# A change to a kernel

A Trainium2 kernel in raw Bass. Each change is traced through the code before it is run; then its result is given, and at the end why.

## The inputs

From the reference program:

~~~python
D_MODEL = 1024
BATCH = 1
SEQ = 256
DEPTH = 2
DEC_BATCH = 8
DEC_SEQ = 8
PAST_LEN = 1024
PAGE_SIZE = 128
H_A = 4
DK_A = 64
DV_A = 128
RET_CHUNK = 128
H_B = 4
DH_B = 64
DIL_PATTERNS = ((128, 1), (512, 4), (2048, 16))
WIN_MAX = 2048
H_C = 4
DQK_C = 32
DV_C = 64
H_X = 4
DH_X = D_MODEL // H_X
N_MEM = 256
D_FF = 2816
N_BUCKETS = 32
MAX_DISTANCE = 128
BLOCK = 128
ROPE_BASE = 10000.0
LN_EPS = 1e-5
RMS_EPS = 1e-6
NEG_INF = -1e30
DEEPNORM_ALPHA = (2 * DEPTH) ** 0.25
DEEPNORM_BETA = (8 * DEPTH) ** -0.25
IN_SPLITS = (H_A * DK_A, H_A * DK_A, H_A * DV_A, H_A * DV_A, H_B * DH_B, H_B * DH_B, H_B * DH_B, H_C * 2 * DQK_C, H_C * 2 * DQK_C, H_C * DV_C)
D_IN = sum(IN_SPLITS)
D_MIX = H_A * DV_A + H_B * DH_B + H_C * DV_C
kernel_name = "hybrid_ret_dilated_diff_step"
~~~

The reference program's inputs, by name, type and shape:

~~~text
x_prompt: float32 [1, 256, 1024]
x_sample: float32 [8, 8, 1024]
mem_prompt: float32 [1, 256, 1024]
cache_diff_k: float32 [80, 2, 128, 4, 64]
cache_diff_v: float32 [80, 2, 128, 4, 64]
cache_win_k: float32 [8, 2, 1024, 4, 64]
cache_win_v: float32 [8, 2, 1024, 4, 64]
state_ret: float32 [8, 2, 4, 64, 128]
cache_mem_k: float32 [8, 2, 256, 4, 256]
cache_mem_v: float32 [8, 2, 256, 4, 256]
page_table: int32 [8, 8]
w_in: float32 [2, 1024, 3072]
w_out: float32 [2, 1024, 1024]
diff_lambda: float32 [2, 4, 32]
diff_subln_g: float32 [2, 64]
rel_bias: float32 [32, 8]
w_xq: float32 [2, 1024, 1024]
w_xk: float32 [2, 1024, 1024]
w_xv: float32 [2, 1024, 1024]
w_xo: float32 [2, 1024, 1024]
ffn1_in: float32 [2, 1024, 5632]
ffn1_out: float32 [2, 2816, 1024]
ffn2_in: float32 [2, 1024, 5632]
ffn2_out: float32 [2, 2816, 1024]
ln_g: float32 [2, 4, 1024]
ln_b: float32 [2, 4, 1024]
~~~

## The kernel

This version passes the check below. Parts that the changes do not touch are left out, as marked.

~~~python
import math
from contextlib import ExitStack
import numpy as np
# ... lines 4 to 9 stand in the diff
AX = mybir.AxisListType
P = 128
D = 1024
KD = D // P
SEQ, DB, DT = 256, 8, 8
NS = DB * DT
T = SEQ + NS
L = 2
PAST, PAGE = 1024, 128
NPG = PAST // PAGE
F = 2816
NF = F // P
HX = 4
NH = 2 * HX
NBUCKET = 32
# ... lines 25 to 27 left out
ALPHA = (2 * L) ** 0.25
LN_EPS, RMS_EPS = 1e-5, 1e-6
NEG = -1e30
LOW = -3.0e38
XSCALE = 256.0 ** -0.5
RING = 4
# ... lines 34 to 39 stand in the diff
ITEMS = MIXER + CROSS
NI = len(ITEMS)
# ... lines 42 to 48 stand in the diff
    def __init__(self, sem, per_layer, first=0):
        self.sem, self.per_layer, self.first = sem, per_layer, first
    def upto(self, layer, n):
        return layer * self.per_layer + (self.first + n)
def view(ap, dims):
    ap = ap[:]
    return bass.AP(ap.tensor, ap.offset, [list(ap.ap[0])] + [list(d) for d in dims])
def build(nc, a, o):
    ctx = ExitStack()
    with ctx:
        def sb(name, shape, dt=F32):
            return ctx.enter_context(nc.sbuf_tensor(name, shape, dt))
        def sem(name):
            return ctx.enter_context(nc.semaphore(name))
# ... lines 63 to 77 stand in the diff
        bias_dd = sb("bias_dd", [P, PAST])
        bias_dn = sb("bias_dn", [P, 4, NS])
        bias_wd = sb("bias_wd", [64, WK])
# ... lines 81 to 89 left out
        gate = sb("gate", [P, 2, T])
        params = sb("params", [P, L, 130])
        cur = sb("cur", [P, 130])
        subg = sb("subg", [P, L, 64])
        curg = sb("curg", [P, 64])
        stat = sb("stat", [P, 2, 16])
        small = sb("small", [P, 64])
        bn = sb("bn", [P, 3, 2, 6])
        mean_var = sb("mean_var", [P, 3, 2])
# ... lines 99 to 104 stand in the diff
        memT = hflat[:, 0:2048].rearrange("p (a b) -> p a b", a=KD)
        mkT = hflat[:, 2048:4096].rearrange("p (a b) -> p a b", a=KD)
        mvt = hflat[:, 4096:6144].rearrange("p (a b) -> p a b", a=2)
# ... lines 108 to 110 left out
        qc = tflat[:, 0:2048].rearrange("p (c b r) -> p c b r", c=KD, b=DB)
# ... lines 112 to 136 left out
        lamv = hflat[:, 6320:6320 + 256].rearrange("p (l v d) -> p l v d", l=L, v=4)
# ... lines 138 to 140 left out
        w_ready = [signal(f"w_ready{i}", 16 * SLOTS // RING) for i in range(RING)]
        w_used = signal("w_used", SLOTS, RING)
        k_ready = [signal(f"k_ready{i}", 16 * (4 * NPG + 8)) for i in range(2)]
        v_ready = [signal(f"v_ready{i}", 16 * (4 * NPG + 8)) for i in range(2)]
        const_in = sem("const_in")
        hank_in = sem("hank_in")
        brow_out = sem("brow_out")
        set_pe, set_act, set_dve = sem("set_pe"), sem("set_act"), sem("set_dve")
        dve_step = signal("dve_step", DVE_STEPS)
        own_set = sem("own_set")
# ... lines 151 to 156 stand in the diff
        tok_psum = signal("tok_psum", 8)
        var_done = signal("var_done", 4)
        sd_done = signal("sd_done", 4)
# ... lines 160 to 163 left out
        x_act = signal("x_act", 16, 1)
        x_dve = signal("x_dve", 16, 1)
        fm_psum = signal("fm_psum", 4)
        fm_done = signal("fm_done", 8)
        tm_psum = signal("tm_psum", 8)
# ... lines 169 to 181 stand in the diff
        rt_dve = signal("rt_dve", 2)
        k_decayed = signal("k_decayed", 1)
# ... lines 184 to 206 left out
        out_st = signal("out_st", 32)
# ... lines 208 to 213 left out
        passed = {e: sem(f"passed_{e}") for e in ("sp", "pe", "dve")}
        def wait_apart(eng, name, awaited, value):
            eng.wait_ge(awaited, value)
            eng.sem_inc(passed[name], 1)
        block = ctx.enter_context(nc.Block())
        CONSTS = [(xT[:], "x"), (decay[:], "decay"), (decay_s[:], "decay_s"), (qdec[:], "qdec"),
# ... lines 220 to 224 left out
        def _(sp):
            for dst, name in CONSTS:
                sp.dma_start(dst, a[name]).then_inc(const_in, 16)
            for dst, name, n in ((lamv, "diff_lambda", L * 128), (subg, "diff_subln_g", L * 64)):
                sp.dma_start(view(dst, [[1, n]]), bass.AP(a[name].tensor, 0, [[0, P], [1, n]])).then_inc(const_in, 16)
# ... lines 230 to 232 left out
            for h in range(NH):
                src = bass.AP(a["brow"].tensor, h * NU + OFF - 255, [[1, P], [1, 256]])
                sp.dma_start(hank[:, h, :], src).then_inc(hank_in, 16)
            for h in range(HX):
                for dst, h0 in ((hank_w, 0), (hank_d, HX)):
                    src = bass.AP(a["brow"].tensor, (h0 + h) * NU, [[1, DT], [1, 1032]])
                    sp.dma_start(dst[DT * h:DT * h + DT, :], src).then_inc(hank_in, 16)
            sp.wait_ge(const_in, 16 * (len(CONSTS) + 2))
            with sp.Fori(0, L) as l:
                def page_numbers(g):
                    return [nc.values_load_multi_w_load_instructions(
                        pt[0:1, bass.ds(g * (2 * NPG) + b2 * NPG, NPG)], [mybir.EngineType.SP],
                        min_val=0, max_val=a["dk"].shape[0] - 1)[1] for b2 in range(2)]
                def pages(numbers, what, ready, slot0):
                    for b2 in range(2):
                        for pg in range(NPG):
# ... lines 249 to 258 stand in the diff
                    for b2 in range(2):
                        src = a[name][bass.ds(l, 1), bass.ds(g * 2 + b2, 1)].rearrange("a b p c -> (a b p) c")
                        sp.dma_start(cache[:, slot0 + b2, 0:n], src).then_inc(ready[b2].sem, 16)
                def win_keys(g):
                    pair("wk", s_psum, 4, g, k_ready, 0, 2 * WK)
                def win_values(g):
                    pair("wv", o_psum, 4, g, v_ready, 2, 2 * WK)
                def cross_keys(g, before):
# ... lines 267 to 276 stand in the diff
                             view(fm[:, 2, 0:1], [[4 * T, 2], [1, 2 * T]])).then_inc(out_prj.sem, 16)
                sp.dma_start(o["tm"][bass.ds(l, 1)].rearrange("a p g c -> (a p) g c"),
                             view(tmat(0, P, 0, 1536, 1), [[2048, 3], [1, 512]])).then_inc(out_prj.sem, 16)
                for g in range(1, 4):
                    numbers.append(page_numbers(g))
                    diff_keys(numbers[g], g)
                    if g > 1:
                        diff_values(numbers[g - 1], g - 1)
                win_keys(0)
                diff_values(numbers[3], 3)
# ... lines 287 to 292 left out
                wait_apart(sp, "sp", st_act.sem, st_act.upto(l, 1))
                sp.dma_start(layer_of(o["s_pro"], l), view(s_pro, [[1, 512]])).then_inc(out_st.sem, 16)
                sp.wait_ge(st_dve.sem, st_dve.upto(l, 4))
                sp.dma_start(layer_of(o["s_dec"], l), view(s_dec, [[1, 2048]])).then_inc(out_st.sem, 16)
# ... lines 297 to 299 left out
                cross_keys(1, len(MIXER))
                with sp.Fori(2, 4) as g:
                    cross_keys(g, len(MIXER))
                    cross_values(g - 1, len(MIXER))
                cross_values(3, len(MIXER))
                sp.wait_ge(mk_act.sem, mk_act.upto(l, 8))
# ... lines 306 to 317 stand in the diff
            with pool.Fori(0, L) as l:
                def load(name, r, at, idx):
                    n = a[name].shape[2]
                    pool.wait_ge(w_used.sem, w_used.upto(l, 1 - RING) + at)
                    pool.dma_start(ring[:, r, 0:n],
                                   a[name][bass.ds(l * (a[name].shape[0] // L) + idx, 1)].rearrange("a p c -> (a p) c")
                                   ).then_inc(w_ready[r].sem, 16)
                pos, index = 0, {"w16": 0, "w11": 0}
                for name, count in SEGMENTS:
                    whole = count // RING * RING
                    with pool.Fori(0, whole // RING) as turn:
                        i = turn * RING
                        for j in range(RING):
                            load(name, (pos + j) % RING, i + (pos + j), i + (index[name] + j))
                    for j in range(whole, count):
                        load(name, (pos + j) % RING, pos + j, index[name] + j)
                    pos += count
                    index[name] += count
        @block.tensor
        def _(pe):
            mm = nc.tensor.matmul
# ... lines 339 to 346 stand in the diff
                last = mm(ps[0:NH, i, 0:w], rel, onehot[:, 512 * i:512 * i + w], start=True, stop=True)
            last.then_inc(set_pe, 1)
            pe.wait_ge(hank_in, 16 * (NH + 2 * HX))
            for h in range(NH):
                last = mm(ps[:, 3 + h // 2, 256 * (h % 2):256 * (h % 2) + 256], selJ, hank[:, h, :],
                          start=True, stop=True)
            last.then_inc(set_pe, 1)
            mm(ps[:, 0, :], sel_d, hank_d[:, 0:512], start=True, stop=True)
            mm(ps[:, 1, :], sel_d, hank_d[:, 512:1024], start=True, stop=True)
            mm(ps[:, 2, 0:DT], sel_d, hank_d[:, 1024:1032], start=True, stop=True).then_inc(set_pe, 1)
            pe.wait_ge(set_dve, 4)
            mm(ps[0:64, 0, 0:256], sel_w, hank_w[:, 0:512].rearrange("p (a c) -> p a c", c=16)[:, :, 0:8],
               start=True, stop=True)
            mm(ps[0:64, 1, :], sel_w, hank_w[:, 512:1024], start=True, stop=True)
            mm(ps[0:64, 2, 0:DT], sel_w, hank_w[:, 1024:1032], start=True, stop=True).then_inc(set_pe, 1)
            pe.wait_ge(set_dve, 5)
            with pe.Fori(0, L) as l:
                def slot(pos, add=0):
                    r = w_ready[pos % RING]
                    pe.wait_ge(r.sem, r.upto(l, 16 * (pos // RING + 1)) + add)
                    return ring[:, pos % RING, :]
# ... lines 368 to 381 stand in the diff
                        i = turn * RING
                        for j in range(RING):
                            chunk(j, i)
                    for j in range(whole, NF):
                        chunk(j, 0)
                    pe.wait_ge(gate_done.sem, gate_done.upto(l, NF * (u + 1)))
                def back_to_tokens(u, m):
                    pe.wait_ge(res_done.sem, res_done.upto(l, 8 * u + m + 1))
                    for g in range(3):
                        w = min(P, T - P * g)
# ... lines 392 to 406 stand in the diff
                    back_to_tokens(u, KD - 1)
                def chunks(pos0, src, n, free, even):
                    for m in range(KD):
                        if m % 2 == 0:
                            w = slot(pos0 + m // 2)
                        free(m)
                        for k in range(KD):
                            last = mm(ps[:, m % 2, 0:n], w[:, ((m % 2) * KD + k) * P:((m % 2) * KD + k + 1) * P],
                                      src[:, k, :], start=(k == 0), stop=(k == KD - 1))
                        last.then_inc((w_used if m % 2 else even).sem, 1)
                        yield m
                def project(u, pos0):
# ... lines 419 to 421 left out
                    for m in chunks(pos0, xT, T, free, out_psum):
                        if m:
                            back_to_tokens(u, m - 1)
                    back_to_tokens(u, KD - 1)
# ... lines 426 to 436 left out
                def projections():
# ... lines 438 to 442 left out
                    for n in range(4):
                        for g in range(3):
# ... lines 445 to 452 left out
                            for k in range(KD):
# ... lines 454 to 458 left out
                                if g == 2 and k % 4 == 3:
                                    last.then_inc(w_used.sem, 1)
                            if g < 2:
                                last.then_inc(tm_psum.sem, 1)
                def memory():
# ... lines 464 to 469 left out
                    for n in range(2):
                        for g in range(2):
# ... lines 472 to 475 left out
                            for k in range(KD):
# ... lines 477 to 481 left out
                                if g == 1 and k % 4 == 3:
                                    last.then_inc(w_used.sem, 1)
# ... lines 484 to 490 left out
                def scores(i, first):
# ... lines 492 to 535 left out
                    last.then_inc(s_psum.sem, 1)
# ... lines 537 to 565 left out
                def values(i, first):
# ... lines 567 to 571 left out
                    if kind in ("diff_dec", "win_dec"):
                        nk, rows, w, col, v0 = (8, 128, 32, 64, 256) if kind == "diff_dec" else (6, 64, 16, 32, 0)
                        cache_in(v_ready, n if kind == "diff_dec" else 4 + n)
                        for hp in range(2):
                            for b2 in range(2):
                                at = w * (2 * hp + b2)
# ... lines 578 to 611 left out
                    last.then_inc(o_psum.sem, 1)
# ... lines 613 to 619 left out
                def retention():
                    pe.wait_ge(o_done.sem, o_done.upto(l, len(MIXER)))
# ... lines 622 to 645 left out
                    for h in range(HX):
# ... lines 647 to 649 left out
                        t, at = aT[h % 2], P * h
# ... lines 651 to 661 left out
                    for h in range(HX):
                        at = P * h
# ... lines 664 to 668 left out
                    for h in range(HX):
                        for g in range(2):
                            last = mm(ps[0:64, 0, P * h:P * h + P], kd[:, g, h, :], tmat(0, P, g, 512 + P * h, P),
                                      start=(g == 0), stop=(g == 1))
                    last.then_inc(st_psum.sem, 1)
                    for g, bank in enumerate((1, 4, 5, 2)):
                        for h in range(HX):
                            last = mm(ps[:, bank, P * h:P * h + P],
                                      view(kx[:, h, 2 * g, 0:1], [[1, P]]), tmat(0, NS, 2, 512 + P * h, P),
# ... lines 678 to 684 left out
                    for i, c in enumerate((0, 1, 2, 3, 6, 7)):
                        if i >= 2:
                            pe.wait_ge(y_act.sem, y_act.upto(l, i - 1))
                        for g in range(3):
                            w = min(P, T - P * g)
                            col = P * min(i, 5)
# ... lines 691 to 699 stand in the diff
                pe.wait_ge(fm_done.sem, fm_done.upto(l, 8))
                pe.wait_ge(tm_act.sem, tm_act.upto(l, 3))
                pe.wait_ge(tm_dve.sem, tm_dve.upto(l, 9))
                pe.wait_ge(q_built.sem, q_built.upto(l, 1))
                attention(0, len(MIXER))
                retention()
                project(1, POS_MIX + 12)
                memory()
                back_to_features(1)
                x_ready(2)
# ... lines 710 to 712 left out
                for _ in chunks(POS_MIX + 24, xT, T, free, qx_psum):
                    pass
                pe.wait_ge(qx_act.sem, qx_act.upto(l, 8))
                attention(len(MIXER), NI)
# ... lines 717 to 725 stand in the diff
            fn = nc.scalar.activation
# ... lines 727 to 745 stand in the diff
                    act.wait_ge(par_done.sem, par_done.upto(l, u + 1))
                    fn(tok[:, 1, :], banks(4, 0, P, 1024), ACT.Identity, bias=lnst[:, 1, 2:3],
# ... lines 748 to 757 stand in the diff
                            act.wait_ge(w_used.sem, w_used.upto(l, POS_MIX + 16 + m // 2 + 1))
                        else:
                            act.wait_ge(mk_psum.sem, mk_psum.upto(l, m // 2 + 1))
                        fn(mkT[:, m, :], ps[:, m % 2, 0:256], ACT.Copy).then_inc(mk_act.sem, 1)
                def exponentials(i):
# ... lines 763 to 769 left out
                    for j, (r0, r1, at, w) in enumerate(parts):
                        cross = kind[:5] == "cross"
                        src = banks(b0, r0, r1, 512)[:, at:at + w] if cross else p[r0:r1, at:at + w]
                        last = fn(p[r0:r1, at:at + w], src, ACT.Exp, bias=st[r0:r1, 4 + j:5 + j],
                                  scale=XSCALE if cross else 1.0, accum_out=st[r0:r1, 8 + j:9 + j])
                    last.then_inc(e_done.sem, 1)
                def copies(i):
                    kind, n = ITEMS[i]
                    t = pT[i % 2]
                    for b in range(BATCHES[i]):
                        act.wait_ge(t_psum.sem, t_psum.upto(l, BEFORE[i] + b + 1))
                        if kind == "diff_dec":
                            last = (fn(t[:, 512 * b:512 * b + 512], ps[:, 6, :], ACT.Copy) if b < 2 else
                                    fn(t[0:NS, 1024:1152], ps[0:NS, 6, 0:P], ACT.Copy))
                        elif kind == "win_dec":
                            fn(t[:, 0:384], ps[:, 6, 0:384], ACT.Copy)
                            last = fn(t[0:NS, 384:448], ps[0:NS, 6, 384:448], ACT.Copy)
                        else:
                            w = {"cross_dec": 128, "cross_pro": 512}.get(kind, 384)
                            last = fn(t[:, 0:w], ps[:, 6, 0:w], ACT.Copy)
                        last.then_inc(t_done.sem, 1)
                def attention(first, end):
                    exponentials(first)
                    for i in range(first, end):
# ... lines 794 to 800 stand in the diff
                        act.wait_ge(w_used.sem, w_used.upto(l, POS_MIX + m // 2 + 1))
                    else:
                        act.wait_ge(fm_psum.sem, fm_psum.upto(l, m // 2 + 1))
                    scale = {0: 64 ** -0.5, 2: 32 ** -0.5}.get(m // 2, 1.0)
                    fn(fm[:, m, :], ps[:, m % 2, 0:T], ACT.Copy, scale=scale).then_inc(fm_done.sem, 1)
                for g in range(3):
                    if g < 2:
                        act.wait_ge(tm_psum.sem, tm_psum.upto(l, 4 + g + 1))
                    else:
                        act.wait_ge(w_used.sem, w_used.upto(l, POS_MIX + 4 + 6))
                    w = min(P, T - P * g)
                    fn(tmat(0, w, g, 1024, 512), ps[0:w, 2 + (6 + g) % 2, :], ACT.Silu).then_inc(tm_act.sem, 1)
                attention(0, len(MIXER))
                for b, dst, scale in ((0, qTp, 1.0), (1, kTp, 0.125)):
                    act.wait_ge(rt_psum.sem, rt_psum.upto(l, b + 1))
                    fn(view(dst, [[1, 512]]), ps[:, b, :], ACT.Copy, scale=scale).then_inc(rt_act.sem, 1)
                for g, bank in ((0, 6), (1, 7), (2, 3)):
                    act.wait_ge(ro_psum.sem, ro_psum.upto(l, 1 if g < 2 else 2))
                    w = min(P, T - P * g)
                    for h in range(HX):
                        last = fn(ytok[0:w, g, P * h:P * h + P], ps[0:w, bank, P * h:P * h + P], ACT.Square,
# ... lines 822 to 824 left out
                fn(view(s_pro, [[1, 512]]), ps[0:64, 0, :], ACT.Copy).then_inc(st_act.sem, 1)
                act.wait_ge(rss_done.sem, rss_done.upto(l, 1))
                fn(small[:, 24:48], small[:, 0:24], ACT.Sqrt).then_inc(rsd_done.sem, 1)
                for i, c in enumerate((0, 1, 2, 3, 6, 7)):
                    act.wait_ge(y_psum.sem, y_psum.upto(l, i + 1))
                    fn(xT[:, c, :], ps[:, i % 2, 0:T], ACT.Copy).then_inc(y_act.sem, 1)
                norm(1, mk_copies)
                act.wait_ge(qc_zero.sem, qc_zero.upto(l, 1))
                for m in range(KD):
                    if m % 2:
                        act.wait_ge(w_used.sem, w_used.upto(l, POS_MIX + 24 + m // 2 + 1))
                    else:
                        act.wait_ge(qx_psum.sem, qx_psum.upto(l, m // 2 + 1))
                    fn(qxT[:, m, :], ps[:, m % 2, 0:SEQ], ACT.Copy)
# ... lines 839 to 846 stand in the diff
            V = nc.vector
            dve.sem_inc(x_dve.sem, 1)
            dve.sem_inc(gate_done.sem, 2)
# ... lines 850 to 860 left out
            dve.wait_ge(const_in, 16 * (len(CONSTS) + 2))
            V.tensor_scalar(yT[:], xT[:], ALPHA, None, ALU.mult)
            dve.wait_ge(set_pe, 1)
            V.tensor_tensor(brow, banks(0, 0, NH, NU), counts, ALU.add).then_inc(set_dve, 1)
            lv = lamv[:, :, :, :]
            own_step(V.tensor_tensor(lamt.rearrange("p (l v d) -> p l v d", l=L, v=2), lv[:, :, 0::2, :], lv[:, :, 1::2, :],
                                     ALU.mult))
            V.tensor_reduce(small[:, 0:4], lamt.rearrange("p (a d) -> p a d", d=32), AX.X, ALU.add).then_inc(set_dve, 1)
# ... lines 869 to 872 left out
            V.tensor_tensor(view(bias_dn[:, 0, 0:1], [[DT, 32], [1, DT]]), view(ps[:, 2, 0:1], [[0, 32], [1, DT]]),
                            view(mask_d[:, 0, 0:1], [[1, 32], [0, DT]]), ALU.add).then_inc(set_dve, 1)
# ... lines 875 to 877 left out
            V.tensor_tensor(view(bias_wn[:, 0, 0:1], [[DT, 32], [1, DT]]), view(ps[0:64, 2, 0:1], [[0, 32], [1, DT]]),
                            view(mask_w[:, 0, 0:1], [[1, 32], [0, DT]]), ALU.add).then_inc(set_dve, 1)
            dve.wait_ge(set_act, 1)
            for i in range(L):
                own_step(V.tensor_tensor(params[:, i, 128:129], small[:, 5 + 2 * i:6 + 2 * i], small[:, 4 + 2 * i:5 + 2 * i],
                                         ALU.subtract))
                own_step(V.tensor_tensor(params[:, i, 128:129], params[:, i, 128:129], lconst[:, i:i + 1], ALU.subtract))
                V.scalar_tensor_tensor(params[:, i, 129:130], lconst[:, 5:6], params[:, i, 128:129], lconst[:, 4:5],
                                       ALU.mult, ALU.add)
                own_step(V.tensor_scalar(subg[:, i, :], subg[:, i, :], lconst[:, 2 + i:3 + i], None, ALU.mult))
            with dve.Fori(0, L) as l:
# ... lines 889 to 895 left out
                        dve.wait_ge(dve_step.sem, dve_step.upto(l, step[0]))
                V.tensor_copy(cur[:], params[:, bass.ds(l, 1), :].rearrange("p a c -> p (a c)"))
# ... lines 898 to 909 stand in the diff
                        for j in range(RING):
                            chunk(j, i)
                    for j in range(whole, NF):
                        chunk(j, 0)
                def statistics(half):
                    for g in range(3):
# ... lines 916 to 926 stand in the diff
                    dve.wait_ge(tok_psum.sem, tok_psum.upto(l, 2 * u + 2))
                    link(statistics(1), alone=True)
                    for g in range(3):
                        w = min(P, T - P * g)
                        last = V.bn_aggr(mean_var[0:w, g, :], bn[0:w, g, :, :].rearrange("p a b -> p (a b)"))
                    link(last)
                    V.tensor_scalar(lnst[:, :, 0], mean_var[:, :, 1], LN_EPS, None, ALU.add).then_inc(var_done.sem, 1)
                    dve.wait_ge(sd_done.sem, sd_done.upto(l, u + 1))
                    link(V.reciprocal(lnst[:, :, 1], lnst[:, :, 1]))
                    V.scalar_tensor_tensor(lnst[:, :, 2], mean_var[:, :, 0], -1.0, lnst[:, :, 1], ALU.mult, ALU.mult)\
                        .then_inc(par_done.sem, 1)
                    for g in (0, 2):
                        w = min(P, T - P * g)
                        last = V.tensor_scalar(tok[0:w, g, :], banks(2 + 2 * g, 0, w, 1024), mean_var[0:w, g, 0:1],
                                               lnst[0:w, g, 1:2], ALU.subtract, ALU.mult)
                    last.then_inc(norm_dve.sem, 1)
                    if fill:
                        fill()
                    for m in range(1, KD, 2):
# ... lines 946 to 956 stand in the diff
                            dve.wait_ge(w_used.sem, w_used.upto(l, pos0 + m // 2 + 1))
                        else:
                            dve.wait_ge(out_psum.sem, out_psum.upto(l, 4 * (u - 1) + m // 2 + 1))
                    return ready
                def token_major(n):
                    for g in range(3):
                        if g < 2:
                            dve.wait_ge(tm_psum.sem, tm_psum.upto(l, 2 * n + g + 1))
                        else:
                            dve.wait_ge(w_used.sem, w_used.upto(l, POS_MIX + 4 + 2 * n + 2))
                        w = min(P, T - P * g)
                        V.tensor_copy(tmat(0, w, g, 512 * n, 512), ps[0:w, 2 + (3 * n + g) % 2, :]).then_inc(tm_dve.sem, 1)
                def rotate():
# ... lines 970 to 972 left out
                    def half(g, i):
                        return view(tmat(0, P, g, 32 * i, 1), [[64, 8], [1, 32]])
                    for g in range(3):
                        for i, (x, t) in enumerate(((0, cos), (1, sin), (0, sin), (1, cos))):
                            last = V.tensor_tensor(rp[i][:, g, :, :], half(g, x), bc(t, g), ALU.mult)
# ... lines 978 to 996 left out
                def maxima(i):
                    kind, n = ITEMS[i]
                    p, st, b0 = prob[i % 2], stat[:, i % 2, :], 3 * (i % 2)
                    if kind[:5] != "cross":
                        wait_apart(dve, "dve", s_psum.sem, s_psum.upto(l, i + 1))
                    else:
                        dve.wait_ge(s_psum.sem, s_psum.upto(l, i + 1))
# ... lines 1004 to 1020 left out
                    else:
# ... lines 1022 to 1024 left out
                        V.tensor_scalar(st[0:r1, 4:4 + k], st[0:r1, 0:k], -XSCALE, None, ALU.mult).then_inc(m_done.sem, 1)
# ... lines 1026 to 1047 left out
                def outputs(i):
                    kind, n = ITEMS[i]
                    dve.wait_ge(o_psum.sem, o_psum.upto(l, i + 1))
# ... lines 1051 to 1082 left out
                def retention():
# ... lines 1084 to 1087 left out
                    V.tensor_tensor(kx[:, :, :, :], view(tmat(0, NS, 2, 256, 1), [[64, HX], [0, DB], [1, 64]]),
                                    view(kmask[:, 0, 0:1], [[DB, HX], [1, DB], [0, 64]]), ALU.mult).then_inc(k_decayed.sem, 1)
# ... lines 1090 to 1094 left out
                    V.tensor_scalar(view(kTs, [[1, 256]]), ps[0:64, 3, 0:256], 0.125, None, ALU.mult).then_inc(rt_dve.sem, 1)
# ... lines 1096 to 1117 left out
                    V.tensor_scalar(small[:, 12:24], small[:, 12:24], 1.0 / P, RMS_EPS, ALU.mult, ALU.add)\
# ... lines 1119 to 1121 left out
                    for g, bank in ((0, 6), (1, 7), (2, 3)):
                        w = min(P, T - P * g)
                        for h in range(HX):
                            V.scalar_tensor_tensor(ytok[0:w, g, P * h:P * h + P], ps[0:w, bank, P * h:P * h + P],
                                                   small[0:w, 36 + 4 * g + h:37 + 4 * g + h],
                                                   tmat(0, w, g, 1024 + P * h, P), ALU.mult, ALU.mult)
                    heads = view(ytok[:, 0, 512:513], [[768, 3], [64, HX], [1, 64]])
                    link(V.tensor_tensor(heads, heads, view(small[:, 24:25], [[HX, 3], [1, HX], [0, 64]]), ALU.mult))
                    V.tensor_tensor(heads, heads, view(curg[:, 0:1], [[0, 3], [0, HX], [1, 64]]), ALU.mult)\
                        .then_inc(y_done.sem, 1)
                def mv_copies():
                    for n in range(2):
                        for g in range(2):
                            if g == 0:
                                dve.wait_ge(mv_psum.sem, mv_psum.upto(l, n + 1))
# ... lines 1137 to 1144 stand in the diff
                token_major(3)
                spread_queries()
                attention(0, len(MIXER))
                retention()
# ... lines 1149 to 1158 stand in the diff
    c = {}
    c["ident"] = np.eye(P, dtype=f)
    c["selJ"] = np.eye(P, dtype=f)[::-1].copy()
# ... lines 1162 to 1171 left out
    half = NBUCKET // 2
    large = half + (np.log(np.maximum(n, 1).astype(f) / half) / math.log(128 / half) * half).astype(np.int32)
    bucket = np.where(n < half, n, np.minimum(large, NBUCKET - 1))
# ... lines 1175 to 1194 left out
    part = np.arange(P) // 64
    pair = np.arange(4)
# ... lines 1197 to 1203 left out
    pos = np.zeros((3, P), f)
    pos[0], pos[1] = np.arange(P), P + np.arange(P)
# ... lines 1206 to 1287 left out
~~~

## The check

Each version is built for the chip and then run in the instruction-level simulator with its race detector on. The run must end, and the outputs must be finite and agree with the reference within bounds. A version can fail by a data race, a semaphore race, a deadlock, NaN or inf, wrong values, a read of memory that it has not written, or a refusal by the build. The simulator fills memory that was never written with NaN and refuses most reads of bytes that still belong to an earlier tile. The race detector takes semaphore waits and drains, with what follows from them, as order. Queue order serves between TensorE's matmuls and transposes, except in the row-tile case below; on another engine it does not order a compute instruction's write after an earlier compute instruction's read, whatever the distance. It also counts as data races, when nothing orders them, two engines on one PSUM bank and 32-partition quadrant, reads included; two matmuls from different row tiles of one tiling mode into one bank and quadrant; and two Pool instructions in which different Q7 cores both read or both write the same 16 partitions, the cores being counted from each operand's start partition. A wait on an engine's compute instruction covers its earlier compute instructions. Most reads of SBUF or PSUM bytes last written under another tensor's name are refused, padding included.

## Change 1, to the kernel above

~~~diff
--- before.py
+++ after.py
@@ -4,6 +4,7 @@
 import concourse.bass as bass
 from concourse import mybir
 F32 = mybir.dt.float32
+F32R = mybir.dt.float32r
 I32 = mybir.dt.int32
 ALU = mybir.AluOpType
 ACT = mybir.ActivationFunctionType
@@ -34,6 +35,7 @@
 SEGMENTS = [("w16", 22), ("w11", 16), ("w16", 32), ("w16", 22), ("w11", 16)]
 SLOTS = sum(n for _, n in SEGMENTS)
 POS_FFN1, POS_MIX, POS_FFN2 = 0, 38, 70
+FFN_SLOTS = NF + 2 * KD
 assert SLOTS % RING == 0
 MIXER = [(k, i) for k in ("diff_dec", "win_dec", "win_pro", "diff_pro") for i in range(4)]
 CROSS = [(k, i) for k in ("cross_dec", "cross_pro") for i in range(4)]
@@ -42,7 +44,6 @@
 BATCHES = [3 if k == "diff_dec" else 1 for k, _ in ITEMS]
 BEFORE = [sum(BATCHES[:i]) for i in range(NI)]
 NB = sum(BATCHES)
-LEAD = 1 + NI - (len(MIXER) + 4)
 DVE_STEPS = 79
 CHUNK_DECAY = [float(np.float32(np.exp(DT * np.log1p(-2.0 ** (-5.0 - h))))) for h in range(HX)]
 class Signal:
@@ -63,15 +64,20 @@
         def signal(name, per_layer, first=0):
             return Signal(sem(name), per_layer, first)
         ring = sb("ring", [P, RING, 2048])
+        cache_at = nc.sbuf_base
         cache = sb("cache", [P, 4, 2048])
+        xT_at = nc.sbuf_base
         xT = sb("xT", [P, KD, T])
         yT = sb("yT", [P, KD, T])
         tok = sb("tok", [P, 3, 1024])
+        hid_at = nc.sbuf_base
         hid = sb("hid", [P, NF, T])
+        fm_at = nc.sbuf_base
         fm = sb("fm", [P, 8, T])
         arena = sb("arena", [P, 4480])
         qd = sb("qd", [P, 2, DB, 64])
         qw = sb("qw", [P, 2, DB, 32])
+        s_dec_at = nc.sbuf_base
         s_dec = sb("s_dec", [P, 4, HX, P])
         s_pro = sb("s_pro", [64, HX, P])
         bias_pro = sb("bias_pro", [P, NH, 256])
@@ -99,6 +105,14 @@
         lnst = sb("lnst", [P, 3, 3])
         pt = sb("pt", [1, DB * NPG], I32)
         ps = ctx.enter_context(nc.psum_tensor("ps", [P, 8, 512], F32))
+        def part(name, shape, at):
+            return nc.alloc_sbuf_tensor_at(name, shape, F32R, offset=at)
+        w_high = part("w_high", [P, 2, 2048], cache_at)
+        w_low = part("w_low", [P, 2, 2048], cache_at + 2 * 2048 * 4)
+        x_high = part("x_high", [P, KD, T], s_dec_at)
+        x_low = part("x_low", [P, KD, T], xT_at)
+        h_high = part("h_high", [P, NF, T], hid_at)
+        h_low = part("h_low", [P, NF, T], fm_at)
         hflat = hid[:, :, :].rearrange("p a b -> p (a b)")
         def tmat(r0, r1, g, c, n):
             return hflat[r0:r1, 2048 * g + c:2048 * g + c + n]
@@ -151,6 +165,12 @@
         cur_done = signal("cur_done", 1)
         a_psum = signal("a_psum", 2 * NF)
         silu_done = signal("silu_done", 2 * NF)
+        hi_w = signal("hi_w", 2 * FFN_SLOTS)
+        lo_w = signal("lo_w", 2 * FFN_SLOTS)
+        hi_x = signal("hi_x", 8, 4)
+        lo_x = signal("lo_x", 8)
+        prod_done = signal("prod_done", 2 * NF)
+        hi_h = signal("hi_h", 2 * NF)
         gate_done = signal("gate_done", 2 * NF, 2)
         out_psum = signal("out_psum", 8)
         res_done = signal("res_done", 32)
@@ -169,13 +189,13 @@
         tm_act = signal("tm_act", 3)
         tm_dve = signal("tm_dve", 9)
         q_built = signal("q_built", 1)
-        s_psum = signal("s_psum", NI, LEAD)
+        s_psum = signal("s_psum", NI)
         m_done = signal("m_done", NI)
         e_done = signal("e_done", NI)
         p_done = signal("p_done", NI)
         t_psum = signal("t_psum", NB)
         t_done = signal("t_done", NB)
-        o_psum = signal("o_psum", NI, LEAD)
+        o_psum = signal("o_psum", NI)
         o_done = signal("o_done", NI)
         rt_psum = signal("rt_psum", 4)
         rt_act = signal("rt_act", 2)
@@ -249,10 +269,12 @@
                             src = a[what][bass.ds(numbers[b2][pg], 1), bass.ds(l, 1)].rearrange("a b p c -> (a b p) c")
                             sp.dma_start(cache[:, slot0 + b2, 256 * pg:256 * pg + 256], src).then_inc(ready[b2].sem, 16)
                 def diff_keys(numbers, before):
-                    wait_apart(sp, "sp", s_psum.sem, s_psum.upto(l, before))
+                    if before:
+                        wait_apart(sp, "sp", s_psum.sem, s_psum.upto(l, before))
                     pages(numbers, "dk", k_ready, 0)
                 def diff_values(numbers, before):
-                    wait_apart(sp, "sp", o_psum.sem, o_psum.upto(l, before))
+                    if before:
+                        wait_apart(sp, "sp", o_psum.sem, o_psum.upto(l, before))
                     pages(numbers, "dv", v_ready, 2)
                 def pair(name, used, before, g, ready, slot0, n):
                     sp.wait_ge(used.sem, used.upto(l, before) + g)
@@ -267,10 +289,11 @@
                     pair("ck", s_psum, before, g, k_ready, 0, 2048)
                 def cross_values(g, before):
                     pair("cv", o_psum, before, g, v_ready, 2, 2048)
+                numbers = [page_numbers(0)]
+                wait_apart(sp, "sp", w_used.sem, w_used.upto(l, POS_FFN1 + FFN_SLOTS))
+                diff_keys(numbers[0], 0)
+                diff_values(numbers[0], 0)
                 sp.dma_start(view(s_dec, [[1, 2048]]), layer_of(a["state"], l)).then_inc(st_in.sem, 16)
-                numbers = [page_numbers(0)]
-                diff_keys(numbers[0], len(MIXER) + 4 - NI)
-                diff_values(numbers[0], len(MIXER) + 4 - NI)
                 sp.wait_ge(fm_done.sem, fm_done.upto(l, 8))
                 sp.wait_ge(tm_dve.sem, tm_dve.upto(l, 9))
                 sp.dma_start(o["fm"][bass.ds(l, 1)].rearrange("a p c t -> (a p) c t"),
@@ -306,12 +329,12 @@
                 sp.dma_start(layer_of(o["mk"], l), view(mkT, [[1, 2048]])).then_inc(out_mem.sem, 16)
                 sp.wait_ge(mv_dve.sem, mv_dve.upto(l, 4))
                 sp.dma_start(layer_of(o["mv"], l), view(mvt, [[1, 2048]])).then_inc(out_mem.sem, 16)
-                wait_apart(sp, "sp", out_st.sem, out_st.upto(l, 32))
             sp.wait_ge(x_act.sem, x_act.upto(L - 1, 16))
             sp.wait_ge(x_dve.sem, x_dve.upto(L - 1, 16))
             sp.dma_start(o["x"], xT[:]).then_inc(out_x, 16)
             sp.wait_ge(out_prj.sem, out_prj.upto(L - 1, 32))
             sp.wait_ge(out_mem.sem, out_mem.upto(L - 1, 32))
+            sp.wait_ge(out_st.sem, out_st.upto(L - 1, 32))
             sp.wait_ge(out_x, 16)
         @block.gpsimd
         def _(pool):
@@ -339,8 +362,6 @@
             def tr(out, in_):
                 return nc.tensor.transpose(out, in_, ident[0:in_.shape[0], 0:in_.shape[0]])
             pe.sem_inc(w_used.sem, RING)
-            pe.sem_inc(s_psum.sem, LEAD)
-            pe.sem_inc(o_psum.sem, LEAD)
             pe.wait_ge(const_in, 16 * (len(CONSTS) + 2))
             for i in range(3):
                 w = min(512, NU - 512 * i)
@@ -368,14 +389,20 @@
                 def x_ready(u):
                     pe.wait_ge(x_dve.sem, x_dve.upto(l, 4 * u))
                     wait_apart(pe, "pe", x_act.sem, x_act.upto(l, 4 * u))
-                def ffn_in(u, pos0):
+                def split_product(out, r, tile, high, low, first, last):
+                    w = slice(tile * P, (tile + 1) * P)
+                    mm(out, w_high[:, r, w], high, start=first, stop=False)
+                    mm(out, w_high[:, r, w], low, start=False, stop=False)
+                    return mm(out, w_low[:, r, w], high, start=False, stop=last)
+                def ffn_in(u):
+                    wait_apart(pe, "pe", lo_x.sem, lo_x.upto(l, 4 * (u + 1)))
                     def chunk(j, i):
-                        w = slot(pos0 + j, 4 * i)
+                        pe.wait_ge(lo_w.sem, lo_w.upto(l, FFN_SLOTS * u + j + 1) + i)
                         pe.wait_ge(gate_done.sem, gate_done.upto(l, NF * u + j - 1) + i)
                         for half, done in ((0, a_psum), (1, w_used)):
                             for k in range(KD):
-                                last = mm(ps[:, 2 * (j % 2) + half, 0:T], w[:, (half * KD + k) * P:(half * KD + k + 1) * P],
-                                          xT[:, k, :], start=(k == 0), stop=(k == KD - 1))
+                                last = split_product(ps[:, 2 * (j % 2) + half, 0:T], j % 2, half * KD + k,
+                                                     x_high[:, k, :], x_low[:, k, :], k == 0, k == KD - 1)
                             last.then_inc(done.sem, 1)
                     whole = NF // RING * RING
                     with pe.Fori(0, whole // RING) as turn:
@@ -392,15 +419,16 @@
                         last = tr(ps[0:w, 2 + 2 * g + m // 4, P * (m % 4):P * (m % 4) + P], yT[:, m, P * g:P * g + w])
                     if m % 4 == 3:
                         last.then_inc(tok_psum.sem, 1)
-                def project_ffn(u, pos0):
+                def project_ffn(u, f):
                     for m in range(KD):
                         if m >= 2:
                             pe.wait_ge(res_done.sem, res_done.upto(l, 8 * u + m - 1))
                         for half in range(2):
-                            w = slot(pos0 + 2 * m + half)
+                            pe.wait_ge(lo_w.sem, lo_w.upto(l, FFN_SLOTS * f + NF + 2 * m + half + 1))
                             for k in range(11):
-                                last = mm(ps[:, m % 2, 0:T], w[:, k * P:(k + 1) * P], hid[:, 11 * half + k, :],
-                                          start=(half == 0 and k == 0), stop=(half == 1 and k == 10))
+                                last = split_product(ps[:, m % 2, 0:T], half, k, h_high[:, 11 * half + k, :],
+                                                     h_low[:, 11 * half + k, :], half == 0 and k == 0,
+                                                     half == 1 and k == 10)
                             last.then_inc(w_used.sem, 1)
                         if m:
                             back_to_tokens(u, m - 1)
@@ -691,9 +719,8 @@
                             last = tr(ps[:, i % 2, P * g:P * g + w], ytok[0:w, g, col:col + P])
                         last.then_inc(y_psum.sem, 1)
                     pe.wait_ge(y_act.sem, y_act.upto(l, 6))
-                x_ready(0)
-                ffn_in(0, POS_FFN1)
-                project_ffn(0, POS_FFN1 + NF)
+                ffn_in(0)
+                project_ffn(0, 0)
                 back_to_features(0)
                 x_ready(1)
                 projections()
@@ -717,9 +744,8 @@
                 pe.wait_ge(o_done.sem, o_done.upto(l, NI))
                 project(2, POS_MIX + 28)
                 back_to_features(2)
-                x_ready(3)
-                ffn_in(1, POS_FFN2)
-                project_ffn(3, POS_FFN2 + NF)
+                ffn_in(1)
+                project_ffn(3, 1)
                 back_to_features(3)
         @block.scalar
         def _(act):
@@ -727,19 +753,39 @@
             act.sem_inc(x_act.sem, 1)
             act.wait_ge(set_dve, 2)
             fn(small[:, 4:8], small[:, 0:4], ACT.Exp).then_inc(set_act, 1)
+            act.wait_ge(const_in, 16 * (len(CONSTS) + 2))
+            fn(x_high[:], xT[:], ACT.Copy).then_inc(hi_x.sem, 4)
             with act.Fori(0, L) as l:
+                def high_weights(f, s, add=0):
+                    pos = (POS_FFN1, POS_FFN2)[f] + s
+                    n = 2048 if s < NF else 11 * P
+                    r = w_ready[pos % RING]
+                    act.wait_ge(r.sem, r.upto(l, 16 * (pos // RING + 1)) + 4 * add)
+                    if s >= 2:
+                        act.wait_ge(w_used.sem, w_used.upto(l, pos - 1) + add)
+                    fn(w_high[:, pos % 2, 0:n], ring[:, pos % RING, 0:n], ACT.Copy).then_inc(hi_w.sem, 1)
+                high_weights(0, 0)
+                high_weights(0, 1)
                 act.wait_ge(cur_done.sem, cur_done.upto(l, 1))
-                def ffn_gate(u, pos0):
-                    def chunk(j, i, c):
+                def ffn_gate(u):
+                    def chunk(j, i):
                         act.wait_ge(a_psum.sem, a_psum.upto(l, NF * u + j + 1) + i)
                         fn(gate[:, j % 2, :], ps[:, 2 * (j % 2), 0:T], ACT.Silu).then_inc(silu_done.sem, 1)
+                        high_weights(u, j + 2, i)
                     whole = NF // RING * RING
                     with act.Fori(0, whole // RING) as turn:
                         i = turn * RING
                         for j in range(RING):
-                            chunk(j, i, i + j)
+                            chunk(j, i)
                     for j in range(whole, NF):
-                        chunk(j, 0, j)
+                        chunk(j, 0)
+                    for s in range(NF + 2, FFN_SLOTS):
+                        high_weights(u, s)
+                def high_x(u, pair):
+                    act.wait_ge(x_act.sem, x_act.upto(l, 4 * u + pair + 1))
+                    act.wait_ge(x_dve.sem, x_dve.upto(l, 4 * u + pair + 1))
+                    c = slice(2 * pair, 2 * pair + 2)
+                    fn(x_high[:, c, :], xT[:, c, :], ACT.Copy).then_inc(hi_x.sem, 1)
                 def norm(u, fill=None):
                     act.wait_ge(var_done.sem, var_done.upto(l, u + 1))
                     fn(lnst[:, :, 1], lnst[:, :, 0], ACT.Sqrt).then_inc(sd_done.sem, 1)
@@ -748,10 +794,16 @@
                        scale=lnst[:, 1, 1:2]).then_inc(norm_act.sem, 1)
                     if fill:
                         fill()
+                    if u == 2:
+                        act.wait_ge(out_st.sem, out_st.upto(l, 32))
                     for m in range(0, KD, 2):
                         act.wait_ge(xt_psum.sem, xt_psum.upto(l, 8 * u + m + 1))
                         fn(xT[:, m, :], ps[:, 0, 0:T], ACT.Identity, bias=cur[:, 64 + 8 * u + m:65 + 8 * u + m], scale=cur[:, 8 * u + m:8 * u + m + 1]
                            ).then_inc(x_act.sem, 1)
+                        if u >= 2 and m:
+                            high_x(u, m // 2 - 1)
+                    if u >= 2:
+                        high_x(u, 3)
                 def mk_copies():
                     for m in range(KD):
                         if m % 2:
@@ -794,7 +846,7 @@
                         copies(i)
                         if i + 1 < end:
                             exponentials(i + 1)
-                ffn_gate(0, POS_FFN1)
+                ffn_gate(0)
                 norm(0)
                 for m in range(8):
                     if m % 2:
@@ -839,8 +891,10 @@
                     fn(qc[:, m, :, DT * (m // 2):DT * (m // 2) + DT],
                        ps[:, m % 2, SEQ:T].rearrange("p (b t) -> p b t", b=DB), ACT.Copy).then_inc(qx_act.sem, 1)
                 attention(len(MIXER), NI)
+                high_weights(1, 0)
+                high_weights(1, 1)
                 norm(2)
-                ffn_gate(1, POS_FFN2)
+                ffn_gate(1)
                 norm(3)
         @block.vector
         def _(dve):
@@ -898,12 +952,29 @@
                 V.tensor_copy(curg[:], subg[:, bass.ds(l, 1), :].rearrange("p a c -> p (a c)")).then_inc(cur_done.sem, 1)
                 wait_apart(dve, "dve", cur_done.sem, cur_done.upto(l, 1))
                 neglam, sign = cur[:, 128:129], cur[:, 129:130]
+                def low_weights(f, s, add=0):
+                    pos = (POS_FFN1, POS_FFN2)[f] + s
+                    n = 2048 if s < NF else 11 * P
+                    dve.wait_ge(hi_w.sem, hi_w.upto(l, FFN_SLOTS * f + s + 1) + add)
+                    V.tensor_tensor(w_low[:, pos % 2, 0:n], ring[:, pos % RING, 0:n],
+                                    w_high[:, pos % 2, 0:n].bitcast(F32), ALU.subtract).then_inc(lo_w.sem, 1)
+                def low_x(f, pair):
+                    dve.wait_ge(hi_x.sem, hi_x.upto(l, 4 * (f - 1) + pair + 1))
+                    c = slice(2 * pair, 2 * pair + 2)
+                    V.tensor_tensor(x_low[:, c, :], xT[:, c, :], x_high[:, c, :].bitcast(F32), ALU.subtract)\
+                        .then_inc(lo_x.sem, 1)
                 def ffn_gate(u, pos0):
                     def chunk(j, i):
                         dve.wait_ge(silu_done.sem, silu_done.upto(l, NF * u + j + 1) + i)
                         dve.wait_ge(w_used.sem, w_used.upto(l, pos0 + j + 1) + i)
-                        V.tensor_tensor(hid[:, bass.ds(i + j, 1), :], gate[:, j % 2:j % 2 + 1, :],
-                                        ps[:, 2 * (j % 2) + 1:2 * (j % 2) + 2, 0:T], ALU.mult).then_inc(gate_done.sem, 1)
+                        h, c = gate[:, j % 2:j % 2 + 1, :], bass.ds(i + j, 1)
+                        V.tensor_tensor(h, h, ps[:, 2 * (j % 2) + 1:2 * (j % 2) + 2, 0:T], ALU.mult).then_inc(prod_done.sem, 1)
+                        dve.wait_ge(prod_done.sem, prod_done.upto(l, NF * u + j + 1) + i)
+                        V.tensor_copy(h_high[:, c, :], h).then_inc(hi_h.sem, 1)
+                        dve.wait_ge(hi_h.sem, hi_h.upto(l, NF * u + j + 1) + i)
+                        V.tensor_tensor(h_low[:, c, :], h, h_high[:, c, :].bitcast(F32), ALU.subtract)\
+                            .then_inc(gate_done.sem, 1)
+                        low_weights(u, j + 2, i)
                     whole = NF // RING * RING
                     with dve.Fori(0, whole // RING) as turn:
                         i = turn * RING
@@ -916,11 +987,13 @@
                         w = min(P, T - P * g)
                         last = V.bn_stats(bn[0:w, g, half, :], ps[0:w, 2 + 2 * g + half, :])
                     return last
-                def norm(u, scale, ready, fill=None):
+                def norm(u, scale, ready, fill=None, after=None):
                     for m in range(KD):
                         ready(m)
                         V.scalar_tensor_tensor(yT[:, m, :], ps[:, m % 2, 0:T], scale, yT[:, m, :], ALU.mult, ALU.add)\
                             .then_inc(res_done.sem, 1)
+                        if after:
+                            after(m)
                         if m == 6:
                             dve.wait_ge(tok_psum.sem, tok_psum.upto(l, 2 * u + 1))
                             statistics(0)
@@ -946,11 +1019,25 @@
                         dve.wait_ge(xt_psum.sem, xt_psum.upto(l, 8 * u + m + 1))
                         V.tensor_scalar(xT[:, m, :], ps[:, 1, 0:T], cur[:, 8 * u + m:8 * u + m + 1],
                                         cur[:, 64 + 8 * u + m:65 + 8 * u + m], ALU.mult, ALU.add).then_inc(x_dve.sem, 1)
-                    dve.wait_ge(x_dve.sem, x_dve.upto(l, 4 * u + 4))
-                    dve.wait_ge(x_act.sem, x_act.upto(l, 4 * u + 4))
-                    V.tensor_scalar(yT[:], xT[:], ALPHA, None, ALU.mult)
-                def ffn_out(pos0):
-                    return lambda m: dve.wait_ge(w_used.sem, w_used.upto(l, pos0 + NF + 2 * m + 2))
+                        if m > 1:
+                            residual(u, m // 2 - 1)
+                    residual(u, 3)
+                def residual(u, pair):
+                    dve.wait_ge(x_dve.sem, x_dve.upto(l, 4 * u + pair + 1))
+                    dve.wait_ge(x_act.sem, x_act.upto(l, 4 * u + pair + 1))
+                    c = slice(2 * pair, 2 * pair + 2)
+                    V.tensor_scalar(yT[:, c, :], xT[:, c, :], ALPHA, None, ALU.mult)
+                    if u == 2:
+                        low_x(1, pair)
+                def ffn_out(f):
+                    def ready(m):
+                        if m < KD - 1:
+                            low_weights(f, NF + 2 * m + 2)
+                        dve.wait_ge(w_used.sem, w_used.upto(l, (POS_FFN1, POS_FFN2)[f] + NF + 2 * m + 2))
+                    def after(m):
+                        if m < KD - 1:
+                            low_weights(f, NF + 2 * m + 3)
+                    return ready, after
                 def square_out(u, pos0):
                     def ready(m):
                         if m % 2:
@@ -1137,8 +1224,13 @@
                             else:
                                 dve.wait_ge(w_used.sem, w_used.upto(l, POS_MIX + 20 + 2 * n + 2))
                             V.tensor_copy(mvt[:, g, 512 * n:512 * n + 512], ps[:, g, :]).then_inc(mv_dve.sem, 1)
+                for pair in range(4):
+                    low_x(0, pair)
+                low_weights(0, 0)
+                low_weights(0, 1)
                 ffn_gate(0, POS_FFN1)
-                norm(0, 0.5, ffn_out(POS_FFN1))
+                ready, after = ffn_out(0)
+                norm(0, 0.5, ready, after=after)
                 token_major(0)
                 rotate()
                 token_major(1)
@@ -1149,10 +1241,11 @@
                 norm(1, 1.0, square_out(1, POS_MIX + 12), mv_copies)
                 V.memset(view(tok[:, 0, 0:1], [[1, 2048]]), 0.0).then_inc(qc_zero.sem, 1)
                 attention(len(MIXER), NI)
-                norm(2, 1.0, square_out(2, POS_MIX + 28))
+                norm(2, 1.0, square_out(2, POS_MIX + 28), after=lambda m: low_weights(1, m - 4) if m in (4, 5) else None)
                 wait_apart(dve, "dve", out_mem.sem, out_mem.upto(l, 32))
                 ffn_gate(1, POS_FFN2)
-                norm(3, 0.5, ffn_out(POS_FFN2))
+                ready, after = ffn_out(1)
+                norm(3, 0.5, ready, after=after)
                 assert step[0] == DVE_STEPS, step[0]
 def constants():
     f = np.float32
~~~

### Trace

1. Hunks in order.
 - F32R, FFN_SLOTS = 22+16 = 38; LEAD removed.
 - Offsets recorded. New F32R tensors lie over old bytes: w_high/w_low on cache, x_high on s_dec, x_low on xT, h_high on hid, h_low on fm.
 - New semaphores hi_w, lo_w, hi_x (first 4), lo_x, prod_done, hi_h; s_psum and o_psum start at 0.
 - SP: page waits dropped when `before` is 0, w_used wait added, the state load moved after the pages, the out_st wait moved to the end.
 - PE: split_product, three matmuls per tile; x_ready(0) and x_ready(3) removed.
 - ACT: high_weights, high_x, an out_st wait in norm(2).
 - DVE: low_weights, low_x, product in gate, h_high, h_low, residual by pairs, `after` callbacks.

2. Sizes. x_high takes 8*320*4 = 10240 bytes; s_dec is 4*4*128*4 = 8192 and s_pro 4*128*4 = 2048, sum 10240. h_low takes 22*320*4 = 28160; fm 10240 plus arena 4480*4 = 17920 gives 28160. w_high and w_low are 16384 each, cache 32768. x_low equals xT. No overlay spills past its hosts.

3. Does the weight split keep its slots? For s >= 2, high for pos writes w_high[pos%2] after w_used.upto(l, pos-1), so slots up to pos-2 are consumed. In the loop, j=0, turn 2: i=8, s=10, pos%4=2, wait 16*(0+1)+4*8 = 48, the third load of that ring slot. Tail j=20 gives s=22 and n=1408, the w11 width; loop values of s end at 21. The low part waits hi_w for s+1, and PE waits lo_w for the same count before increasing w_used, so a ring reload follows the ACT and DVE reads. Closed by `pe.wait_ge(lo_w.sem, ...)`.

4. Can the FFN loop stall? Chunk 0 needs lo_w 1, done before the loop. ACT chunk 0 then does s=2, needing w_used 1, which PE gives at the end of chunk 0. DVE chunk 0 does low 2; PE chunk 1 needs only low 1. Projection: ready(0) does low 24, needing slot 22 used, which needs low 22 from chunk 20. after(0) does low 25, needing slot 23. PE at m=1 needs low 24 and 25, both issued without needing anything later. Last: after(6) does low 37, and PE m=7 finishes. No cycle.

5. Gate reuse: DVE now rewrites gate[j%2] and reads it for h_low. ACT chunk j+2 waits a_psum, whose PE chunk waited gate_done for j+1 chunks (first=2 included), each increment on the h_low subtraction. Within DVE, prod_done and hi_h are waited before the dependent reads. Ordered.

6. Cache handover. FFN1 to pages: SP waits w_used for 38 slots, after every read of w_high and w_low. Cross to FFN2: high_weights(1,0) follows ACT's attention, whose last exponential followed DVE's wait on s_psum 24; low_weights(1,0) follows `dve.wait_ge(o_psum.sem, ...)` in outputs. Slot 70 loads once slot 66 is used, at m=1 of project(2), and DVE first needs it after m=4. That holds.

7. s_dec bytes. The state load comes after w_used 38 on SP, after PE's x_high reads in FFN1. x_high is rewritten in norm(2) only after `act.wait_ge(out_st.sem, out_st.upto(l, 32))`, which covers both state stores. The removed SP wait at the layer end is replaced by that one and the one at the end.

8. hi_x counts: the initial copy gives 4; f=0, l=0 waits 1 to 4. f=1 waits 5 to 8, met by high_x(2,·). high_x(3,·) gives 9 to 12, awaited by the next layer's f=0. PE waits lo_x 8l+4 and 8l+8. The removed x_ready waits follow through lo_x, since ACT's high_x waited both x_act and x_dve. Counts agree.

9. Does low_x, which writes xT's own bytes, follow every reader of xT? Readers of the values it overwrites are ACT's high_x, the subtraction itself (in place), and DVE's `V.tensor_scalar(yT[:, c, :], xT[:, c, :], ALPHA, None, ALU.mult)`, or in layer 0 the setup's copy into x_high and its yT product. ACT's read is closed by the hi_x wait. For f=0, layer 0, the setup's yT product precedes cur_done's instruction, and `wait_apart(dve, "dve", cur_done.sem, ...)` covers earlier DVE work. In layer 1 the same wait covers residual(3,·).

10. For f=1 there is no such wait. In residual(2, pair), pair 0: DVE waits x_dve for 9 and x_act for 9 beyond the base, issues the product reading xT[:, 0:2, :], then at once calls low_x(1, 0). That waits hi_x 5 and writes x_low[:, 0:2, :], the same bytes. Does hi_x 5 imply the product has read? It comes from ACT's high_x(2,0), which waited x_act and x_dve for pair 0 only. The DVE increment there is attached to the m=1 write of xT, older than the product. The product itself carries no increment, and no compute instruction stands between it and the subtraction to carry one, so no semaphore here covers its read.

11. Could another line order it? Between the product and the subtraction stands only the hi_x wait. For pair 1 the waits in residual are on x_dve 4u+2, also from a write before the earlier products. Pair 3 is issued after the loop with the same shape. The product and the subtraction are neighbours on VectorE. Queue order there does not serve for a write after an earlier read under the check, and the Trainium skill's Vector page warns that the DRAIN between Vector operations is a start-to-start gap, not a visibility fence. The pair is therefore unordered on every schedule, in layer 0 already.

12. Remaining places. Names: norm(3) rewrites xT before the final store, and norm(0) rewrites it after FFN1; x_low is never read as xT. Matmul operands are both F32R, widths 128 and 320, outputs at most one bank. The subtractions read F32 views in SBUF on VectorE. h_low over arena: the lines that place arena's contents are left out, so whether something set once lives there cannot be settled. h_low over fm in FFN2 needs the out_prj store finished; its waits are left out too.

13. Weighing: no stall and no wrong count appears. The fault found is the write-after-read between residual(2, pair)'s product and low_x(1, pair), certain by construction. Anything hidden in arena would be only possible. The forecast is a data race on xT/x_low bytes during norm(2) of the first layer.

Verdict before the run: it fails with a data race (chance of passing: 12 in 100).

### Result

The version read memory that it had not written, or went out of bounds.

~~~text
RuntimeError: Attempt to read data for sbuf tensor hid (id: 11) accessed memory that's potentially conflicting with
  - h_high_53 (line 109, 
~~~

## Trying a fix

The message, cut after "(line 109,", refuses a read of `hid` (id 11) over bytes last written as `h_high_53`; line 109 is the allocation in `part`. FFN1 writes all 128 rows through `V.tensor_copy(h_high[:, c, :], h)`, formerly under `hid`. For g=2, `w` is 64, so `token_major` rewrites rows 0-63 only, yet `half` in `rotate` reads `tmat(0, P, g, ...)`, and the `tm` store reads all rows too. Rows 64-127 of g=2 need a write under `hid` after PE's h_high reads. One memset serves both readers. `h_low` covers `arena` likewise; a stale or once-zeroed read there is only likely, and a memset mends it. Step 10's unordered product and `low_x(1, pair)` is separate; a wait orders it.

~~~diff
--- before.py
+++ after.py
@@ -172,4 +172,5 @@
         prod_done = signal("prod_done", 2 * NF)
         hi_h = signal("hi_h", 2 * NF)
+        scaled = signal("scaled", 4)
         gate_done = signal("gate_done", 2 * NF, 2)
         out_psum = signal("out_psum", 8)
@@ -1027,6 +1028,8 @@
                     dve.wait_ge(x_act.sem, x_act.upto(l, 4 * u + pair + 1))
                     c = slice(2 * pair, 2 * pair + 2)
-                    V.tensor_scalar(yT[:, c, :], xT[:, c, :], ALPHA, None, ALU.mult)
+                    last = V.tensor_scalar(yT[:, c, :], xT[:, c, :], ALPHA, None, ALU.mult)
                     if u == 2:
+                        last.then_inc(scaled.sem, 1)
+                        dve.wait_ge(scaled.sem, scaled.upto(l, pair + 1))
                         low_x(1, pair)
                 def ffn_out(f):
@@ -1232,4 +1235,6 @@
                 ready, after = ffn_out(0)
                 norm(0, 0.5, ready, after=after)
+                V.memset(tmat(NS, P, 2, 0, 2048), 0.0)
+                V.memset(arena[:], 0.0)
                 token_major(0)
                 rotate()
~~~

VectorE has waited for `w_used` 38 in `ready(7)`, so the memsets follow PE's reads of `h_high` and `h_low`. They precede `token_major(0)`, whose `tm_dve` increments cover them for later readers. `scaled` rises by 4 a layer, each count awaited before the overwrite of `xT`. Risks: nonzero data placed once in `arena`, another partly written view past column 6144 of `hid`, or an `arena` write not ordered behind VectorE. The left-out lines keep the chance moderate. Chance of passing: 57 in 100.

The patched version passed the check.

The run confirms that zeroing group 2's padding ends the refusal; no chip run was made. The padding held stale values before too, so this quiets the name check while the used rows stay as they were. The `arena` memset was a guess at left-out lines, and neither it nor the `scaled` wait was tested alone. No printed line shows another place to mend.

## Why change 1 failed

The rule that decides is the check's own: most reads of bytes last written under another tensor's name are refused, padding included. Before the change, the gate's `V.tensor_tensor(hid[:, bass.ds(i + j, 1), :], ...)` had filled all 128 partitions under `hid`, which protected both reads. The message does not show the reading instruction; `rotate` is likely. Likely only the checker objects, since those bytes are FFN values really written, and the printed matmuls take group 2 as `tmat(0, NS, 2, ...)`, 64 rows.

The trace in hindsight. Step 12 checked names only for `x_low`, and then looked at the matmul operands. It did not ask who last wrote the `hid` bytes that `tmat` reads. Setting `w = min(P, T - P * g)` in `token_major` against `tmat(0, P, g, 32 * i, 1)` in `half` would have shown 64 partitions unwritten under `hid`.

Steps 10, 11 and 13 forecast a race between the `yT` product and `low_x`, called certain. The first run stopped on another fault, and the patched version waits on `scaled` there, so these runs neither confirm the race nor refute it. By the stated rule on queue order no printed semaphore closes the pair, but the word certain was not borne out.

Step 11 also misapplied the Trainium skill's Vector page: its DRAIN warning concerns a read after a write, not a write after a read.

To carry over. When a change moves a full-partition write to a new tensor name over an old buffer, list every later read under the old name and compare its partitions with those rewritten under that name, especially for a last group with 64 of 128 rows.
